# A change to a kernel

A Trainium2 kernel in raw Bass. Each change is traced through the code before it is run; then its result is given, and at the end why.

## The inputs

From the reference program:

~~~python
D_MODEL = 2048
BATCH = 1
SEQ = 256
DEPTH = 1
CHUNK = 64
N_META = 16
LEFT_PAD = CHUNK - N_META
Q_BLOCK = 128
MLA_HEADS = 16
Q_LORA = 512
KV_LORA = 512
QK_NOPE = 128
QK_ROPE = 64
V_HEAD = 128
MLA_WIDTH = MLA_HEADS * V_HEAD
MLA_SCALE = (QK_NOPE + QK_ROPE) ** -0.5
RET_HEADS = 8
RET_DK = 256
RET_DV = 256
RET_WIDTH = RET_HEADS * RET_DV
ROPE_BASE = 10000.0
IN_SIZES = (Q_LORA, KV_LORA, QK_ROPE, RET_HEADS * RET_DK, RET_HEADS * RET_DK, RET_WIDTH, RET_WIDTH, D_MODEL, D_MODEL)
IN_WIDTH = sum(IN_SIZES)
N_GROUPS = 4
EXPERTS_PER_GROUP = 8
N_EXPERTS = N_GROUPS * EXPERTS_PER_GROUP
TOP_K = 2
D_FF_EXPERT = 512
MOE_BLOCK = 128
ALPHA = (2.0 * DEPTH) ** 0.25
BETA = (8.0 * DEPTH) ** -0.25
LN_EPS = 1e-5
kernel_name = 'hybrid_mla_retention_hmoe_deepnorm'
_drawn_inputs = setup_inputs
def setup_inputs(seed: int = 0) -> dict:
    key = jax.random.key(seed)
    ks = jax.random.split(key, 24)
    f32 = jnp.float32
    def nrm(k, shape, scale):
        return jax.random.normal(k, shape, f32) * scale
    return {
        'x': nrm(ks[0], (BATCH, SEQ, D_MODEL), 1.0),
        'meta': nrm(ks[1], (N_META, D_MODEL), 1.0),
        'ln_in_g': 1.0 + nrm(ks[2], (D_MODEL,), 0.02),
        'ln_in_b': nrm(ks[3], (D_MODEL,), 0.02),
        'w_in': nrm(ks[4], (DEPTH, D_MODEL, IN_WIDTH), D_MODEL ** -0.5),
        'w_uq': nrm(ks[5], (DEPTH, Q_LORA, MLA_HEADS * (QK_NOPE + QK_ROPE)), Q_LORA ** -0.5),
        'w_ukv': nrm(ks[6], (DEPTH, KV_LORA, MLA_HEADS * (QK_NOPE + V_HEAD)), KV_LORA ** -0.5),
        'cq_g': 1.0 + nrm(ks[7], (DEPTH, Q_LORA), 0.02),
        'ckv_g': 1.0 + nrm(ks[8], (DEPTH, KV_LORA), 0.02),
        'ret_gn_g': 1.0 + nrm(ks[9], (DEPTH, RET_WIDTH), 0.02),
        'w_pa': nrm(ks[10], (DEPTH, MLA_WIDTH, D_MODEL), BETA * MLA_WIDTH ** -0.5),
        'w_pb': nrm(ks[11], (DEPTH, RET_WIDTH, D_MODEL), BETA * RET_WIDTH ** -0.5),
        'w_out': nrm(ks[12], (DEPTH, D_MODEL, D_MODEL), BETA * D_MODEL ** -0.5),
        'ln1_g': 1.0 + nrm(ks[13], (DEPTH, D_MODEL), 0.02),
        'ln1_b': nrm(ks[14], (DEPTH, D_MODEL), 0.02),
        'w_group': nrm(ks[15], (DEPTH, D_MODEL, N_GROUPS), D_MODEL ** -0.5),
        'b_group': nrm(ks[16], (DEPTH, N_GROUPS), 0.01),
        'w_expert': nrm(ks[17], (DEPTH, D_MODEL, N_EXPERTS), D_MODEL ** -0.5),
        'b_expert': nrm(ks[18], (DEPTH, N_EXPERTS), 0.01),
        'w1': nrm(ks[19], (DEPTH, N_EXPERTS, D_MODEL, D_FF_EXPERT), D_MODEL ** -0.5),
        'w3': nrm(ks[20], (DEPTH, N_EXPERTS, D_MODEL, D_FF_EXPERT), D_MODEL ** -0.5),
        'w2': nrm(ks[21], (DEPTH, N_EXPERTS, D_FF_EXPERT, D_MODEL), BETA * D_FF_EXPERT ** -0.5),
        'ln2_g': 1.0 + nrm(ks[22], (DEPTH, D_MODEL), 0.02),
        'ln2_b': nrm(ks[23], (DEPTH, D_MODEL), 0.02),
    }
def setup_inputs(seed=0):
    import zlib
    import numpy as np
    out = dict(_drawn_inputs(seed))
    spreads = {}
    factors = {'w_uq': 2.671,
     'cq_g': 8.0,
     'ckv_g': 8.0,
     'ret_gn_g': 32.166,
     'b_expert': 16.603,
     'ln2_g': 22.495,
     'ln2_b': 22.981,
     'b_group': 40.806}
    for name, (base, spread) in spreads.items():
        noise = np.random.default_rng([zlib.crc32(name.encode()), seed]).standard_normal(out[name].shape)
        drawn = base * np.exp(spread * noise) if base else spread * noise
        out[name] = __import__('jax').numpy.asarray(drawn.astype(out[name].dtype))
    for name, factor in factors.items():
        out[name] = (out[name] * factor).astype(out[name].dtype)
    return out
~~~

## The kernel

This version passes the check below. Parts that the changes do not touch are left out, as marked.

~~~python
from contextlib import ExitStack
import concourse.bass as bass
from concourse import mybir
F32 = mybir.dt.float32
F32R = mybir.dt.float32r
I32 = mybir.dt.int32
U32 = mybir.dt.uint32
ALU = mybir.AluOpType
ACT = mybir.ActivationFunctionType
AXX = mybir.AxisListType.X
P = 128
D_MODEL = 2048
# ... lines 13 to 38 left out
U = 2048
RING1 = 4
RING2 = 8
HELD = 4
# ... lines 43 to 53 left out
def need(eng, sem, value):
    if not isinstance(value, int) or value > 0:
# ... lines 56 to 68 left out
def moe_trunk(nc, ins, out):
# ... lines 70 to 72 left out
    def place(name, shape, at, dtype=F32):
        size = 4
        for s in shape[1:]:
            size *= s
        assert base + at + size <= end, (name, base + at + size, end)
        return nc.alloc_sbuf_tensor_at(name, shape, dtype, offset=base + at)
    def sem(name):
        return ctx.enter_context(nc.semaphore(name))
    with ctx:
        raw1 = place("raw1", [P, RING1, U], 0)
        wl = place("wl", [P, RING1, U], 0, F32R)
        wh = place("wh", [P, RING1, U], 65536, F32R)
# ... lines 85 to 129 left out
        st = place("st", [P, 2, 3 * P], R0 + 6144)
# ... lines 131 to 214 left out
        s_pv = sem("s_pv")
        s_oa = sem("s_oa")
        s_g = sem("s_g")
        s_m = sem("s_m")
        s_dec = sem("s_dec")
        s_sig = sem("s_sig")
        s_sil = sem("s_sil")
        s_vt = sem("s_vt")
        s_rkr = sem("s_rkr")
        s_rqr = sem("s_rqr")
        s_task = sem("s_task")
        s_vn = sem("s_vn")
        s_std = sem("s_std")
        s_on = sem("s_on")
        s_ob = sem("s_ob")
        s_mt = sem("s_mt")
        s_mth = sem("s_mth")
        s_mtl = sem("s_mtl")
        w_in, w_uq, w_ukv = ins["w_in"][0], ins["w_uq"][0], ins["w_ukv"][0]
        w_pa, w_pb, w_out = ins["w_pa"][0], ins["w_pb"][0], ins["w_out"][0]
        def rows(w, u, c0, width=512):
            return w[512 * u:512 * (u + 1), bass.ds(c0, width)].rearrange("(k p) n -> p k n", p=P)
        def unit_view(t, slot, width=512):
            return t[:, slot, 0:4 * width].rearrange("p (k n) -> p k n", k=4)
        CONSTS = [(lng[:, :], ins["ln_in_g"]), (lnb[:, :], ins["ln_in_b"]), (ones[:, :], ins["ones"])]
        LATE = [(cg[:, 0, :], ins["cq_g"]), (cg[:, 1, :], ins["ckv_g"]), (rot[:, :], ins["rot"]),
                (cos_a[:, :], ins["cos_a"]), (sin_a[:, :], ins["sin_a"]), (cos_b[:, :], ins["cos_b"]),
                (sin_b[:, :], ins["sin_b"]), (gng[:, :], ins["ret_gn_g"])]
        N_CONST, N_LATE = len(CONSTS), len(LATE)
        XR = (10, 22)
        X_SPLIT = [sum(y not in XR for y in range(x)) for x in range(25)]
        PAIRS = N_EXP // 2
        SCRATCH_ROWS = 2 * SEQ
        OUTSIDE = 4 * SCRATCH_ROWS
# ... lines 249 to 254 stand in the diff
        yt = place("yt", [P, KD, SEQ], 115712)
        hx = place("hx", [P, KF, 2 * SLOTS], 163840, F32R)
        hx2 = place("hx2", [P, KF, 2 * SLOTS], 131072, F32R)
        yall = place("yall", [P, D_MODEL], 165888)
        ln1g = place("ln1g", [P, D_MODEL], 191488)
        ln1b = place("ln1b", [P, D_MODEL], 183296)
        wr = place("wr", [P, KD, N_GROUPS + N_EXP], 199680)
        g1t = place("g1t", [P, KD], 201984)
        b1t = place("b1t", [P, KD], 202048)
        lgt = place("lgt", [N_GROUPS + N_EXP, SEQ], 199680)
        gwr = place("gwr", [P, KD, N_GROUPS + N_EXP], 202112)
        wsum = place("wsum", [P, 2, N_GROUPS + N_EXP], 204416)
        wsumb = place("wsumb", [P, 2, N_GROUPS + N_EXP], K0 + 3968)
        lraw = place("lraw", [P, TT, N_GROUPS + N_EXP], K0 + 4256)
        negmu = place("negmu", [P, TT], K0 + 4576)
        yrow = place("yrow", [P, TT, 2, D_MODEL], 32768)
        acc = yrow[:, :, 0, :]
        selt = place("selt", [P, SEQ], 133120)
        identr = place("identr", [P, P], 134144, F32R)
        evens = [place("even_hi", [P, D_MODEL], 174080, F32R), place("even_lo", [P, D_MODEL], 135168, F32R)]
        ln2g = place("ln2g", [P, D_MODEL], 196608)
        ln2b = place("ln2b", [P, D_MODEL], 65536 + 2 * 8192)
        M0 = 183296
        ab = place("ab", [P, 2, FF], M0)
        sg = place("sg", [P, 4 * SLOTS], M0 + 4096)
        hv = place("hv", [P, KF, SLOTS], M0 + 5120)
        zeros = place("zeros", [P, 4 * SLOTS], M0 + 5120)
        pg = place("pg", [P, TT, 2 * SLOTS], M0 + 11712, F32R)
        pd = place("pd", [P, TT, 2, 2 * SLOTS], M0 + 7168)
        wdc = place("wdc", [P, TT, 2, 2], M0 + 9216)
        wd = place("wd", [P, TT, N_EXP, 2], M0 + 9248)
        rk_ = place("rk_", [P, TT, N_EXP + 2], M0 + 9760)
        wt = place("wt", [P, TT, N_EXP], M0 + 10048)
        asg = place("asg", [P, TT, N_EXP], M0 + 10304)
# ... lines 289 to 299 left out
        before = place("before", [P, P], K0 + 3072)
# ... lines 301 to 321 left out
        s_xl1 = sem("s_xl1")
# ... lines 323 to 332 left out
        s_raw2 = [sem(f"s_raw2_{i}") for i in range(RING2)]
        s_wh2 = sem("s_wh2")
        s_wl2 = sem("s_wl2")
# ... lines 336 to 347 left out
        s_gt = sem("s_gt")
        s_xg = sem("s_xg")
        s_yc = sem("s_yc")
        s_yh = sem("s_yh")
        s_ye = [sem(f"s_ye{i}") for i in range(2)]
        s_scat = [sem(f"s_scat{i}") for i in range(2)]
        s_all = sem("s_all")
        s_zt = sem("s_zt")
        s_zs = sem("s_zs")
        s_st = sem("s_st")
        s_stc = sem("s_stc")
        s_own = sem("s_own")
        s_cmb = sem("s_cmb")
        s_yy = sem("s_yy")
        s_y = [sem(f"s_y{i}") for i in range(2 * TT)]
        s_ln2 = sem("s_ln2")
        s_fin = sem("s_fin")
        s_next = sem("s_next")
        s_l2 = sem("s_l2")
        s_acc = sem("s_acc")
        s_ln2b = sem("s_ln2b")
        s_sum = sem("s_sum")
        s_mean = sem("s_mean")
        s_sq2 = sem("s_sq2")
        s_res = sem("s_res")
        w1, w3, w2 = ins["w1"][0], ins["w3"][0], ins["w2"][0]
        def split_units(turn, x):
            return (24 - len(XR)) * (turn + x // 24) + X_SPLIT[x % 24] - 1
        def own_rows(par):
            return slice(SLOTS * par, SLOTS * (par + 1))
        def other_rows(par):
            return slice(SLOTS * (1 - par), SLOTS * (2 - par))
        def whole(turn, x):
            return x % 24 in XR or (isinstance(turn, int) and 24 * turn + x == 0)
        def slot2(x):
# ... lines 383 to 388 stand in the diff
            return [*range(4), *range(4, 20)] if first else [*range(-4, 20)]
        def step(x, first):
            return x if first and x < 4 else x + 4
        G_AT = (4, 6, 8, 10, 16, 18, 20, 22)
        FIRST_BANK = (7, 6, 5, 4, 3, 2, 1, 7)
        G_FIRST = (8, 9, 10, 11, 16, 18, 20, 22)
        LAST_BANK = (0, 1, 6, 7)
        FINAL_BANK = ((2, 3, 4, 5), LAST_BANK)
        routed = []
        def sync_experts(sp):
            def load(turn, x, src):
                n = 24 * turn + x if isinstance(turn, int) else None
                if n is not None and n < RING2:
                    if n < 4:
                        sp.wait_ge(s_ob, 2 * RET_PAIRS + 1)
                    else:
                        sp.wait_ge(s_wused, N_UNITS)
                else:
                    if n == RING2:
                        sp.wait_ge(s_zt, 1)
                        for r in range(SCRATCH_ROWS // P):
                            sp.dma_start(yscr[P * r:P * (r + 1), :].rearrange("p (b c) -> p b c", c=4 * SLOTS),
                                         zeros[:, :].unsqueeze(1).broadcast_to([P, KD // 2, 4 * SLOTS])).then_inc(s_zs, 16)
                        sp.wait_ge(s_h1, TT)
                        sp.wait_ge(s_lg, 1)
                        sp.dma_start(ln2g[:, :], ins["ln2_g"].broadcast_to([P, D_MODEL])).then_inc(s_ln2, 16)
                    done(sp, turn, x - RING2)
                sp.dma_start(unit_view(raw2, slot2(x)) if len(src.shape) == 3 else raw2[:, slot2(x), :],
                             src).then_inc(s_raw2[slot2(x)], 16)
            def up(turn, x, w, e):
                v = w[bass.ds(e, 1), :, :].rearrange("a (p k) n -> p (a k) n", p=P)
                for u in range(4):
                    load(turn, x + u, v[:, 4 * u:4 * u + 4, :])
            def down(turn, x, e):
# ... lines 423 to 436 left out
            def one_round(turn, rounds):
# ... lines 438 to 443 left out
                for t in range(TT):
                    for r in range(2):
                        if isinstance(turn, int):
# ... lines 447 to 475 left out
                pool.dma_start(dst[:, :], src.rearrange("a (k p) -> p (a k)", p=P),
                               allow_slow_non_contiguous=True).then_inc(s_c2, 16)
            nc.gpsimd.iota(tokm[:, :], [[P, TT]], -OUTSIDE, 1,
                           allow_small_or_imprecise_dtypes=True).then_inc(s_tok, 1)
        def pool_experts(pool):
            def scatter(filled, par):
                pool.wait_ge(s_h1, TT)
                pool.wait_ge(s_ye[par], filled)
                pool.indirect_dma_start(yscr[:, :], bass.IndirectOffsetOnAxis(dest[0:SLOTS, par:par + 1], 0),
                                        yall[own_rows(par), :], None, bounds_check=SCRATCH_ROWS - 1,
                                        oob_is_err=False).then_inc(s_scat[par], 16)
            def pairs(first, end):
                with pool.Fori(first, end) as p:
                    scatter(p, 0)
                    scatter(p, 1)
            pool.wait_ge(s_h1, TT)
            nc.gpsimd.memset(zeros[:, :], 0.0).then_inc(s_zt, 1)
            pool.wait_ge(s_zs, 16 * (SCRATCH_ROWS // P))
            def rows_there(rounds):
                for par in range(2):
                    pool.wait_ge(s_scat[par], 16 * PAIRS * rounds - 16)
                if not isinstance(rounds, int):
                    pool.wait_ge(s_used2, 24 * PAIRS * rounds - 4)
                nc.gpsimd.tensor_tensor(marks[:, 5:6], half[:, 0:1], half[:, 0:1], ALU.mult).then_inc(s_all, 1)
            pairs(1, PAIRS)
            pool.wait_ge(s_nx, 1)
            more = pool.value_load(nxi[0:1, 0:1], min_val=0, max_val=ROUNDS - 1)
            rows_there(1)
            with pool.If(more > 0):
                with pool.Fori(0, more) as r:
                    pairs(PAIRS * (r + 1), PAIRS * (r + 2))
                    rows_there(r + 2)
        def scalar_experts(act):
            def hi(turn, x):
# ... lines 510 to 520 stand in the diff
                                     ps[:, bank or 7 - q % 2, :].rearrange("p (k a c) -> p k a c", k=2, a=2),
                                     ACT.Copy).then_inc(s_xg, 1)
            def copy_up(turn, x, j, v):
                done(act, turn, x)
                need(act, s_hm, j)
                nc.scalar.activation(ab[:, v, :], ps[:, v, :], ACT.Copy).then_inc((s_ac, s_bc)[v], 1)
            def sigmoid(j):
                act.wait_ge(s_hm, j + 1)
                nc.scalar.activation(sg[:, :], ps[:, 6, 0:4 * SLOTS], ACT.Sigmoid).then_inc(s_sg, 1)
            def outputs(turn, x, j, par, before_):
                done(act, turn, x)
                need(act, s_scat[par], 16 * before_)
                r = own_rows(par)
                nc.scalar.activation(yall[r, :].rearrange("p (b c) -> p b c", b=4), ps[r, 2:6, :],
                                     ACT.Copy, scale=wsc[r, par:par + 1]).then_inc(s_yc, 1)
            def last_outputs(turn):
                for c in range(2):
                    b = LAST_BANK[2 * c]
                    if c == 0:
                        done(act, turn, 23)
                        need(act, s_scat[1], 16 * turn)
                    h = slice(D_MODEL // 2 * c, D_MODEL // 2 * (c + 1))
                    r = own_rows(1)
                    nc.scalar.activation(yall[r, h].rearrange("p (b c) -> p b c", b=2), ps[r, b:b + 2, :],
                                         ACT.Copy, scale=wsc[r, 1:2]).then_inc((s_yh, s_yc)[c], 1)
            def pair(turn, par, first=False, early=None, last=False, rounds=None):
                for x in body(first):
                    k = step(x, first)
                    if k == 11:
# ... lines 550 to 556 stand in the diff
                    if k == 9 and early:
                        early()
                    if k == 0 and not first:
                        sigmoid(2 * turn - 1)
                    if k == 3:
                        copy_up(turn, x, 2 * turn, 0)
                    if k == 7 and not first:
                        outputs(turn, x, 2 * turn - 1, 1, turn - 1)
                    if k == 12 and not early:
                        sigmoid(2 * turn)
                    if k == 15:
                        copy_up(turn, x, 2 * turn + 1, 0)
                    if k == (23 if last else 19):
                        outputs(turn, x, 2 * turn, 0, turn)
                    if k == 20 and last:
                        sigmoid(2 * turn + 1)
                    if k == 10 and last:
                        act.wait_ge(s_st, rounds)
                        nc.scalar.activation(identr[:, :], ident[:, :], ACT.Copy)
                        nc.scalar.activation(selt[:, :], ps[:, 7, 0:SEQ], ACT.Copy, scale=1.0 / ALPHA).then_inc(s_stc, 1)
                    if k in (1, 10) and last:
                        nc.scalar.activation(evens[k == 1][:, :].rearrange("q (p k) -> q k p", k=KD),
                                             (xh1, xl1)[k == 1][:, 1, :, :].bitcast(F32), ACT.Copy).then_inc(s_own, 1)
                    for q in range(8):
                        if k == (G_FIRST if first else G_AT)[q] and not last:
                            gathered(turn + 1, 1 - par, q)
            def one_round(turn, rounds, early=None):
                if not early:
                    for q in range(8):
                        gathered(turn, 0, q)
                    for x in range(HELD):
                        hi(turn, x)
                pair(turn, 0, first=True, early=early)
                pair(turn + 1, 1)
                with act.Fori(1, PAIRS // 2 - 1) as i:
                    pair(turn + 2 * i, 0)
                    pair(turn + 2 * i + 1, 1)
                pair(turn + PAIRS - 2, 0)
                pair(turn + PAIRS - 1, 1, last=True, rounds=rounds)
                last_outputs(turn + PAIRS - 1)
            def weights_exp():
                for n in range(2):
                    act.wait_ge(s_r1, n + 1)
                    dst = eg if n == 0 else ex
                    nc.scalar.activation(dst[:, :, :], dst[:, :, :], ACT.Exp).then_inc(s_r2, 1)
            hi(0, 1)
            for t in range(TT):
# ... lines 604 to 613 stand in the diff
            with act.If(more > 0):
                with act.Fori(0, more) as r:
                    one_round(PAIRS * (r + 1), r + 2)
            act.wait_ge(s_acc, 1)
            nc.scalar.activation(yrow[:, 0, 1, :], acc[:, 0, :], ACT.Identity, accum_out=mv[:, 0, 0:1]).then_inc(s_sum, 1)
            act.wait_ge(s_mean, 1)
            nc.scalar.activation(yrow[:, 0, 1, :], acc[:, 0, :], ACT.Square, bias=negmu[:, 0:1],
                                 accum_out=mv[:, 0, 1:2]).then_inc(s_sq2, 1)
        def vector_experts(dve, own):
            for t in range(TT):
                s = nc.vector.bn_aggr(mv[:, t, :], bst[:, t, :, :].rearrange("p a b -> p (a b)"))
            own.after(s)
            nc.vector.tensor_scalar_add(var[:, 0:2], mv[:, 0:2, 1], EPS).then_inc(s_var, 1)
            own.after(nc.vector.tensor_scalar_mul(negmu[:, :], mv[:, 0:2, 0], -1.0))
            dve.wait_ge(s_c2, 16 * 12)
            dve.wait_ge(s_yt, 4)
            for t in range(TT):
                s = nc.vector.scalar_tensor_tensor(mrg[:, t, :], mrg[:, t, :], negmu[:, t:t + 1], ln1g[:, :],
                                                   ALU.add, ALU.mult)
            own.after(s)
            dve.wait_ge(s_rstd, 2 * RET_PAIRS + 4)
            def stream(t):
                nc.vector.scalar_tensor_tensor(mrg[:, t, :], mrg[:, t, :], rstd[:, t:t + 1], ln1b[:, :], ALU.mult,
                                               ALU.add).then_inc(s_h1, 1)
            def stream_rest(t):
                dve.wait_ge(s_xh1, t + 1)
                nc.vector.tensor_tensor(xl1[:, t, :, :], mrg[:, t, :].rearrange("q (p k) -> q k p", k=KD),
                                        xh1[:, t, :, :].bitcast(F32), ALU.subtract).then_inc(s_xl1, 1)
            def lo(turn, x):
# ... lines 643 to 649 stand in the diff
            def b3(v, n):
                return v.unsqueeze(2).broadcast_to([P, TT, n])
            def first_max(values, n, oh, tmp, top):
                own.after(nc.vector.tensor_reduce(top, values, AXX, ALU.max))
                own.after(nc.vector.tensor_tensor(tmp, values, b3(top, n), ALU.is_ge))
                own.after(nc.vector.scalar_tensor_tensor(tmp, tmp, -64.0, order[:, 0:n].unsqueeze(1).broadcast_to([P, TT, n]),
                                                         ALU.mult, ALU.add))
                own.after(nc.vector.tensor_reduce(top, tmp, AXX, ALU.min))
                own.after(nc.vector.tensor_tensor(oh, tmp, b3(top, n), ALU.is_equal))
            G, E = N_GROUPS, N_EXP
            dve.wait_ge(s_lg, 1)
            for t in range(TT):
                s = nc.vector.scalar_tensor_tensor(lraw[:, t, :], wsumb[:, 0, :], negmu[:, t:t + 1],
                                                   ps[:, 1, (G + E) * t:(G + E) * (t + 1)], ALU.mult, ALU.add)
            own.after(s)
            routed.append(own.count)
            begun = own.count
            for t in range(TT):
                s = nc.vector.scalar_tensor_tensor(lg[:, t, :], lraw[:, t, :], rstd[:, t:t + 1], wsumb[:, 1, :],
                                                   ALU.mult, ALU.add)
            own.after(s)
            gl, el = lg[:, :, 0:G], lg[:, :, G:G + E]
            own.after(nc.vector.tensor_tensor(r1[:, :, 0:G], gl, brt[:, 0:G].unsqueeze(1).broadcast_to([P, TT, G]), ALU.add))
            first_max(r1[:, :, 0:G], G, ohg[:, :, :], r2[:, :, 0:G], rs[:, 0:2])
            own.after(nc.vector.tensor_scalar(gmask[:, :, :], ohg[:, :, :], -1.0, 1e30, ALU.add, ALU.mult))
            own.after(nc.vector.tensor_tensor(r1[:, :, :], el, brt[:, G:G + E].unsqueeze(1).broadcast_to([P, TT, E]), ALU.add))
            r14 = r1[:, :, :].rearrange("p t (g e) -> p t g e", g=G)
            own.after(nc.vector.tensor_tensor(r14, r14, gmask[:, :, :].unsqueeze(3).broadcast_to([P, TT, G, PER_GROUP]), ALU.add))
            first_max(r1[:, :, :], E, oh1[:, :, :], r2[:, :, :], rs[:, 8:10])
            own.after(nc.vector.scalar_tensor_tensor(r1[:, :, :], oh1[:, :, :], -4e30, r1[:, :, :], ALU.mult, ALU.add))
            first_max(r1[:, :, :], E, oh2[:, :, :], r2[:, :, :], rs[:, 8:10])
            routed.extend(range(begun + 1, own.count))
            nc.vector.tensor_tensor(asg[:, :, :], oh1[:, :, :], oh2[:, :, :], ALU.add).then_inc(s_asg, 1)
            dve.wait_ge(s_asg, 1)
# ... lines 684 to 699 left out
            for x in range(HELD):
# ... lines 701 to 781 left out
            def pair(turn, p, first=False, early=None, last=False):
                for x in body(first):
# ... lines 784 to 791 left out
                    if k == 13 and early:
                        hidden(2 * turn, 0, turn)
                    lo(turn, x + HELD)
                    if k in (3, 10) and early:
                        early[k == 10]()
# ... lines 797 to 802 left out
                    if k == 12 and not early:
# ... lines 804 to 806 left out
            def one_round(turn, rounds, early=None):
                if not early:
                    gather_matrix(turn, 0)
                    for x in range(HELD):
                        lo(turn, x)
                pair(turn, 0, first=True, early=early)
                if early:
# ... lines 814 to 821 left out
                return more if early else None
            more = one_round(0, 1, early=(exponents, combine_weights))
# ... lines 824 to 870 left out
        def tensor_experts(pe, turn_stream, logits):
            for j in range(4):
                turn_stream(j)
            def keep_warm(count, bank=4):
                for _ in range(count):
                    nc.tensor.matmul(ps[:, bank, 0:P], ones[:, :], ident[:, :], start=True, stop=True, skip_group_check=True)
# ... lines 877 to 890 left out
            nc.tensor.matmul(ps[:, 7, 0:N_EXP], ones[:, :], asg[:, 0, :], start=True, stop=False)
            nc.tensor.matmul(ps[:, 7, 0:N_EXP], before[:, :], asg[:, 1, :], start=False, stop=True).then_inc(s_rank, 1)
            def gather(g, q, *waits):
                pe.wait_ge(s_pg, g + 1)
                for s, v in waits:
                    need(pe, s, v)
                need(pe, s_xg, 8 * g + max(q - 1, 0))
                bank = ps[:, 7 - q % 2, :].rearrange("p (k a h s) -> p k a h s", k=2, a=2, h=2)
                for b in range(2):
                    for h, src in enumerate((xh1, xl1)):
                        for t in range(TT):
                            m = nc.tensor.matmul(bank[:, b, :, h, :], src[:, t, 2 * q + b, :],
                                                 pg[:, t, :].rearrange("p (a s) -> p a s", a=2),
                                                 start=t == 0, stop=t == 1, skip_group_check=True)
                m.then_inc(s_gt, 1)
            def first_gather(q, h, tiles_):
                bank = ps[:, FIRST_BANK[q], :].rearrange("p (k a h s) -> p k a h s", k=2, a=2, h=2)
                for b in range(2):
                    for t in tiles_:
                        m = nc.tensor.matmul(bank[:, b, :, h, :], (xh1, xl1)[h][:, t, 2 * q + b, :],
                                             pg[:, t, :].rearrange("p (a s) -> p a s", a=2),
                                             start=t == 0, stop=t == 1, skip_group_check=True)
                if h and tiles_[-1] == TT - 1:
                    m.then_inc(s_gt, 1)
            def unit(turn, x, pairs_, start, stop):
                raw = whole(turn, x)
                if raw:
                    pe.wait_ge(s_raw2[slot2(x)], landed2(turn, x))
                else:
                    pe.wait_ge(s_wl2, split_units(turn, x) + 1)
                one = len({id(a[0]) for a in pairs_}) == 1
                for i, (o, s, c) in enumerate(pairs_):
                    st, sp_ = (start and (i == 0 or not one)), (stop and (i == 3 or not one))
                    if raw:
# ... lines 925 to 931 stand in the diff
            def up(turn, x, u, v, par, a):
                o = ps[:, v, :]
                unit(turn, x, [(o, xg[:, par, 4 * u + k, a, :], 512 * k) for k in range(4)], u == 0, u == 3)
            def down(turn, x, c, banks=(2, 3, 4, 5), of=hx):
                unit(turn, x, [(ps[:, banks[nb], :], of[:, c, :], 512 * nb) for nb in range(4)], c == 0, c == 3)
            def mix(turn, j, a, *waits):
                pe.wait_ge(s_ac, j + 1)
                pe.wait_ge(s_bc, j + 1)
                pe.wait_ge(s_pd, turn + 1)
                for s, v in waits:
                    need(pe, s, v)
                for v in range(2):
                    for f in range(KF):
                        c = SLOTS * (4 * v + f)
                        nc.tensor.matmul(ps[:, 6, c:c + SLOTS], ab[:, v, P * f:P * (f + 1)], fold[:, :],
                                         start=True, stop=True, skip_group_check=True)
                for t in range(TT):
                    m = nc.tensor.matmul(ps[:, 7, 0:2], pd[:, t, a, :], wdc[:, t, a, :], start=t == 0, stop=t == 1,
                                         skip_group_check=True)
                m.then_inc(s_hm, 1)
            def pair(turn, par, first=False, early=False, last=False, rounds=None):
                for x in body(first):
                    k = step(x, first)
                    j = 2 * turn
                    if early and k < 4:
                        pe.wait_ge(s_xg, 2 * k + 2)
                    elif k == 0:
                        pe.wait_ge(s_xg, 8 * turn + 8)
                    if k == 0:
                        need(pe, s_ac, j)
                    if early and k == 8:
                        pe.wait_ge(s_mxr, 1)
                        nc.tensor.transpose(ps[0:1, 5, 0:P], rs[:, 18:19], ident[:, :]).then_inc(s_mxt, 1)
                    if k == 16 and early:
# ... lines 966 to 989 left out
                    if early and k == 0:
                        for q in range(2, 7):
                            first_gather(q, 1, (1,))
                    if early and k == 1:
# ... lines 994 to 998 left out
                    if k == (14 if early else 12):
# ... lines 1000 to 1013 left out
            def stream_back(t):
                for c in range(4):
                    for h, src in enumerate((xh1, xl1)):
                        nc.tensor.matmul(ps[:, FINAL_BANK[t][c], :], identr[:, :],
                                         evens[h][:, 512 * c:512 * (c + 1)] if t else
                                         src[:, t, :, 32 * c:32 * (c + 1)].rearrange("q k p -> q p k"),
                                         start=h == 0, stop=False, skip_group_check=True)
            def last_pair_back(t):
                for c in range(4):
                    nc.tensor.matmul(ps[:, FINAL_BANK[t][c], :], selt[:, P * t:P * (t + 1)], yall[:, 512 * c:512 * (c + 1)],
                                     start=False, stop=True, skip_group_check=True).then_inc(s_cmb, 1)
            def one_round(turn, rounds, early=False):
                if not early:
                    for q in range(8):
                        gather(turn, q)
                pair(turn, 0, first=True, early=early)
# ... lines 1030 to 1052 left out
            for t in range(TT):
                keep_warm(8 if t else 3, 0)
                pe.wait_ge(s_xl1, t + 1)
                for q in range(2 if t else 7):
                    first_gather(q, 1, (t,))
            one_round(0, 1, early=True)
# ... lines 1059 to 1070 left out
        def _(sp):
            def load(n, turn, dst, src):
                need(sp, s_wused, n - RING1 + 1 + 4 * turn if n >= RING1 or not isinstance(turn, int) or turn else 0)
# ... lines 1074 to 1095 left out
            for g in range(MLA_PAIRS):
# ... lines 1097 to 1101 left out
                for to, at, width in ((0, 0, head), (head + ROPE, head, NOPE), (head, head + NOPE, ROPE)):
                    sp.dma_start(dst[:, :, to:to + width], src[:, :, at:at + width]).then_inc(s_raw[n % RING1], 16)
# ... lines 1104 to 1126 left out
        def _(act):
            def hi(n, turn=0):
                landed = 16 * (n // RING1 + 1 + turn + more_loads(n))
                act.wait_ge(s_raw[n % RING1], landed)
                need(act, s_wused, n - RING1 + 1 + 4 * turn if n >= RING1 else 0)
                c = 4 * unit_width(n)
                nc.scalar.activation(wh[:, n % RING1, 0:c], raw1[:, n % RING1, 0:c], ACT.Copy).then_inc(s_wh, 1)
# ... lines 1134 to 1138 left out
            def latents(j, last):
# ... lines 1140 to 1142 left out
                nc.scalar.activation(clat[:, j, :, c:LT], ps[:, b:b + 4, c:LT], ACT.Copy)
# ... lines 1144 to 1148 left out
            def latent_hi(j, count):
                act.wait_ge(s_cn, KR * count)
                c = LAT_C0[j]
                nc.scalar.activation((cqh, ckh)[j][:, :, c:LT], csq[:, j, :, c:LT], ACT.Copy).then_inc(s_ch, 1)
            def key_copy(g):
                act.wait_ge(s_wused, N_KV + g + 1)
                b = 4 * (g % 2)
                nc.scalar.activation(kn[:, 2 * g:2 * g + 2, :], ps[:, b:b + 2, 0:LT], ACT.Copy).then_inc(s_kc, 1)
            def query_copy(g):
                act.wait_ge(s_wused, N_Q + g + 1)
                b = 2 * (g % 4)
                nc.scalar.activation(qro[:, 2 * g + 1, :], ps[:, b + 1, 0:SEQ], ACT.Copy).then_inc(s_qc, 1)
                nc.scalar.activation(qn[:, 2 * g:2 * g + 2, :], ps[:, b, :].rearrange("p (a q) -> p a q", a=2),
                                     ACT.Copy).then_inc(s_qc, 1)
# ... lines 1163 to 1170 left out
            def transposed(h):
                act.wait_ge(s_pt, h + 1)
                need(act, s_pv, h - 1)
                nc.scalar.activation(pt[:, h % 2, :], ps[:, 4 + h % 2, 0:3 * P], ACT.Copy)
                nc.scalar.activation(ptm[0:2 * N_META, h % 2, :], ps[0:2 * N_META, 6 + h % 2, SEQ:2 * SEQ],
                                     ACT.Copy).then_inc(s_ptc, 1)
# ... lines 1177 to 1187 left out
            nc.scalar.activation(grow[:, :], ps[0:2 * KD, 7, 0:P], ACT.Copy).then_inc(s_gc0, 1)
            for c in range(2):
# ... lines 1190 to 1192 left out
                nc.scalar.activation(wh[:, 0, U // 2 * c:U // 2 * (c + 1)], raw1[:, 0, U // 2 * c:U // 2 * (c + 1)],
                                     ACT.Copy).then_inc((s_wh0, s_wh)[c], 1)
# ... lines 1195 to 1197 left out
            hi(1)
            affine(4)
            affine(5)
            hi(2)
            affine(6)
            affine(7)
            for n in range(N_GA):
# ... lines 1205 to 1210 left out
                if n == N_KV:
                    act.wait_ge(s_wused, N_KR + 1)
                    nc.scalar.activation(krt[:, :], ps[:, 4, 0:LT], ACT.Copy).then_inc(s_krc, 1)
# ... lines 1214 to 1218 left out
                if n:
                    hi(n + 2)
# ... lines 1221 to 1227 left out
            for i in range(H_MLA + 2):
                if i == 0:
                    query_copy(MLA_PAIRS - 1)
                hi(N_GA + i + 2)
# ... lines 1232 to 1237 left out
            for n in range(N_PA + 2, N_RET):
                hi(n + 2)
            act.wait_ge(s_zero, 1)
            def values(g, x):
                act.wait_ge(s_task, 10 * g + x + 1)
                if x < 2:
                    nc.scalar.activation(vn[:, x, :], ps[:, 6 + x, :], ACT.Copy).then_inc(s_vn, 1)
                else:
                    nc.scalar.activation(vnm[0:N_META, :], ps[0:N_META, 6, :], ACT.Copy).then_inc(s_vn, 1)
# ... lines 1247 to 1249 left out
            def retention(turn, first=False):
                for k in range(16):
                    hi(N_RET + k + 2, 4 * turn)
                    if k == 12:
                        act.wait_ge(s_wused, N_RET + 12 + 16 * turn)
                        act.wait_ge(s_rqr, turn + 1)
                        nc.scalar.activation(vt[:, :, :], ps[:, 2:6, 0:LT], ACT.Copy).then_inc(s_vt, 1)
# ... lines 1257 to 1260 left out
            def gates(turn, first=False):
                for k in range(8):
# ... lines 1263 to 1265 left out
                    hi(N_GB + k + 2, 2 * turn)
# ... lines 1267 to 1276 left out
            for b in range(KD):
                act.wait_ge(s_mt, b + 1)
                nc.scalar.activation(oth[:, b, :], ps[:, b % 8, 0:SEQ], ACT.Copy).then_inc(s_mth, 1)
            def turned(j):
                act.wait_ge(s_yt, j + 1)
                act.wait_ge(s_rd, 4)
                nc.scalar.activation(yt[:, 4 * j:4 * j + 4, :],
                                     ps[:, 2 * j:2 * j + 2, :].rearrange("p b (k q) -> p (b k) q", k=2),
                                     ACT.Copy).then_inc(s_ytc, 1)
            for k in range(14):
                hi(N_OUT + k + 2)
# ... lines 1288 to 1290 left out
            nc.scalar.activation(lgt[:, :], ps[0:N_GROUPS + N_EXP, 0, 0:SEQ], ACT.Copy).then_inc(s_lgc, 1)
            scalar_experts(act)
        @block.vector
        def _(dve):
# ... lines 1295 to 1327 left out
            for c in range(2):
# ... lines 1329 to 1331 left out
                h = slice(U // 2 * c, U // 2 * (c + 1))
# ... lines 1333 to 1486 left out
            def scores(g, x):
                dve.wait_ge(s_task, 10 * g + 4 + x)
                if x < 2:
                    d = decay[:, bass.ds(2 * g + x, 1), :].squeeze(1)
                    b = 7 - x
                    nc.vector.tensor_tensor(st[:, x, 0:2 * P], ps[:, b, 0:2 * P], d, ALU.mult)
                    nc.vector.tensor_tensor(st[:, x, 2 * P:3 * P], ps[:, b, 2 * P:3 * P], d[:, 0:P],
# ... lines 1494 to 1648 left out
        def _(pe):
            def t_unit(n, turn, u, banks, c0=0, width=LT, ready=None, turned=None):
# ... lines 1651 to 1654 left out
                for k in range(4):
# ... lines 1656 to 1659 left out
                    for b, (bank, col, opens) in enumerate(banks):
                        c = 512 * k + P * b
                        for j, (w, s) in enumerate(((wh, hth), (wh, htl), (wl, hth))):
                            m = nc.tensor.matmul(ps[:, bank, col:col + width], w[:, n % RING1, c:c + P],
                                                 s[:, 4 * u + k, c0:c0 + width],
                                                 start=opens and u == 0 and k == 0 and j == 0,
                                                 stop=u == 3 and k == 3 and j == 2, skip_group_check=True)
# ... lines 1667 to 1670 left out
            def n_unit(n, turn, u, bank, srcs, c0, between=None):
                sh, sl = srcs
                need(pe, s_wl, n + 1 + 4 * turn)
                for k in range(4):
                    if k and between:
                        between(4 * u + k - 1)
                    for t in range(TT):
                        c = c0 + P * t
                        for j, (s, w) in enumerate(((sh, wh), (sh, wl), (sl, wh))):
                            m = nc.tensor.matmul(ps[:, bank + t, :], s[:, 4 * u + k, c:c + P],
                                                 w[:, n % RING1, 512 * k:512 * (k + 1)],
                                                 start=u == 0 and k == 0 and j == 0,
                                                 stop=u == 3 and k == 3 and j == 2, skip_group_check=True)
# ... lines 1684 to 1701 left out
            for _ in range(20):
                nc.tensor.matmul(ps[:, 6, 0:P], ident[:, :], ident[:, :], start=True, stop=True, skip_group_check=True)
# ... lines 1704 to 1711 left out
            for _ in range(8):
                nc.tensor.matmul(ps[:, 6, 0:P], ident[:, :], ident[:, :], start=True, stop=True, skip_group_check=True)
# ... lines 1714 to 1743 left out
            def values(g):
# ... lines 1745 to 1749 left out
                for col, c, opens in ((0, X0, True), (2 * VH, X1, False)):
                    for k in range(4):
                        for j, (s, w) in enumerate(((ckh, w4[0]), (ckh, w4[1]), (ckl, w4[0]))):
                            nc.tensor.matmul(ps[:, bank, col:col + 2 * VH], s[:, k, c:c + P],
                                             w[:, k, :, NOPE:NOPE + VH],
                                             start=opens and k == 0 and j == 0, stop=k == 3 and j == 2,
                                             skip_group_check=True)
                if g == 0:
                    pe.wait_ge(s_ckm, 1)
                for k in range(4):
                    for j, w in enumerate(w4):
                        m = nc.tensor.matmul(ps[0:2 * N_META, bank + 1, 0:2 * VH], ckm[:, k, :],
                                             w[:, k, :, NOPE:NOPE + VH], start=k == 0 and j == 0,
                                             stop=k == 3 and j == 1, skip_group_check=True)
                m.then_inc(s_wused, 1)
            def queries(g):
# ... lines 1766 to 1773 left out
                for b, col, opens, part in ((0, 0, True, 0), (0, SEQ, False, 2), (1, 0, True, 1)):
                    for k in range(4):
                        c = 384 * k + P * part
                        for j, (w, s) in enumerate(((wh, cqh), (wh, cql), (wl, cqh))):
                            m = nc.tensor.matmul(ps[:, bank + b, col:col + SEQ], w[:, n % RING1, c:c + P], s[:, k, X0:LT],
                                                 start=opens and k == 0 and j == 0, stop=k == 3 and j == 2,
                                                 skip_group_check=True)
                m.then_inc(s_wused, 1)
            def rotate(g):
                pe.wait_ge(s_qc, 2 * g + 1)
                nc.tensor.matmul(ps[:, 2 * (g % 4) + 1, SEQ:2 * SEQ], rot[:, :], qro[:, 2 * g + 1, :], start=True,
                                 stop=True, skip_group_check=True).then_inc(s_rotd, 1)
            def attend(h):
# ... lines 1787 to 1790 left out
                for t, (c0, kt) in enumerate(((0, KT0), (KT0, KT1))):
                    q = slice(P * t, P * (t + 1))
                    o = ps[:, 4 + h % 2, c0:c0 + kt]
                    nc.tensor.matmul(o, qn[:, h, q], kn[:, h, 0:kt], start=True, stop=False, skip_group_check=True)
                    m = nc.tensor.matmul(o, qro[:, 2 * g, q], kr[:, a, 0:kt], start=False, stop=True, skip_group_check=True)
# ... lines 1796 to 1808 left out
            def weigh(h):
# ... lines 1810 to 1813 left out
                nc.tensor.matmul(o, vx[:, 0, v], pt[:, h % 2, 0:SEQ], start=True, stop=False, skip_group_check=True)
                nc.tensor.matmul(o, vm[:, v], ptm[:, h % 2, :], start=False, stop=False, skip_group_check=True)
                nc.tensor.matmul(o[:, P:SEQ], vx[:, 1, v], pt[:, h % 2, SEQ:3 * P], start=False, stop=True,
                                 skip_group_check=True).then_inc(s_pv, 1)
# ... lines 1818 to 1884 left out
            def ret_scores(g, a):
# ... lines 1886 to 1891 left out
                for c0, w, q0, key in ((0, SEQ, 0, X0), (SEQ, P, P, X1)):
                    for d in range(2):
                        m = nc.tensor.matmul(ps[:, 7 - a, c0:c0 + w], rk[:, a, d, key:key + P], rq[:, a, d, q0:SEQ],
                                             start=d == 0, stop=d == 1, skip_group_check=True)
                m.then_inc(s_task, 1)
            def ret_meta_scores(g):
                pe.wait_ge(s_std, 3 * g + 1)
                for a in range(2):
                    for d in range(2):
                        m = nc.tensor.matmul(ps[0:N_META, 7, SEQ * a:SEQ * (a + 1)], rk[:, a, d, 0:X0],
                                             rq[:, a, d, :], start=d == 0, stop=d == 1, skip_group_check=True)
                m.then_inc(s_task, 1)
            def retain(g, a):
                pe.wait_ge(s_std, 3 * g + 3)
                v = slice(DK * a, DK * (a + 1))
                for t in range(TT):
                    o = ps[:, 6 + a, DK * t:DK * (t + 1)]
                    nc.tensor.matmul(o, stm[:, a, P * t:P * (t + 1)], vnm[:, v], start=True, stop=False,
                                     skip_group_check=True)
                    m = nc.tensor.matmul(o, st[:, a, P * t:P * (t + 1)], vn[:, 0, v], start=False, stop=t == 0,
                                         skip_group_check=True)
                m = nc.tensor.matmul(o, st[:, a, 2 * P:3 * P], vn[:, 1, v], start=False, stop=True,
                                     skip_group_check=True)
# ... lines 1915 to 1974 left out
            def logits(j):
                pe.wait_ge(s_ytc, j + 1)
                for b in range(4 * j, 4 * j + 4):
                    m = nc.tensor.matmul(ps[0:N_GROUPS + N_EXP, 0, 0:SEQ], gwr[:, b, :], yt[:, b, :],
                                         start=b == 0, stop=b == KD - 1, skip_group_check=True)
                if j == 3:
                    m.then_inc(s_lgt, 1)
            for j in range(4):
# ... lines 1983 to 1985 left out
                for u in range(4):
                    n = N_OUT + 4 * j + u
                    pe.wait_ge(s_wl, n + 1)
                    for k in range(4):
                        for t in range(TT):
                            for s, w in ((oth, wh), (oth, wl), (otl, wh)):
                                m = nc.tensor.matmul(ps[:, bank + t, :], s[:, 4 * u + k, P * t:P * (t + 1)],
                                                     w[:, n % RING1, 512 * k:512 * (k + 1)],
                                                     start=u == 0 and k == 0 and s is oth and w is wh,
                                                     stop=u == 3 and k == 3, skip_group_check=True)
# ... lines 1996 to 2062 left out
~~~

## The check

Each version is built for the chip and then run in the instruction-level simulator with its race detector on. The run must end, and the outputs must be finite and agree with the reference within bounds. A version can fail by a data race, a semaphore race, a deadlock, NaN or inf, wrong values, a read of memory that it has not written, or a refusal by the build. The simulator fills memory that was never written with NaN and refuses most reads of bytes that still belong to an earlier tile.

## Change 1, to the kernel above

~~~diff
--- before.py
+++ after.py
@@ -249,6 +249,7 @@
         raw2 = place("raw2", [P, RING2, U], 0)
         wl2 = place("wl2", [P, RING2, U], 0, F32R)
         wh2 = place("wh2", [P, HELD, U], 65536, F32R)
+        wh_e = {n: place(f"wh_e{n}", [P, U], at, F32R) for n, at in ((5, 155648), (6, 165888), (7, 174080))}
         xh1 = place("xh1", [P, TT, KD, P], 98304, F32R)
         xl1 = place("xl1", [P, TT, KD, P], 114688, F32R)
         xg = place("xg", [P, 2, KD, 2, 2 * SLOTS], 131072, F32R)
@@ -383,6 +384,10 @@
             return (x + 4) % RING2
         def landed2(turn, x):
             return 16 * (24 // RING2 * turn + (x + 4) // RING2 + (slot2(x) >= 4))
+        def aside(turn, x):
+            return isinstance(turn, int) and 24 * turn + x in wh_e
+        def wh_of(turn, x):
+            return wh_e[x][:, :] if aside(turn, x) else wh2[:, x % HELD, :]
         def done(eng, turn, x):
             eng.wait_ge(s_used2, 24 * turn + x + 1)
         def body(first):
@@ -510,11 +515,13 @@
                 if whole(turn, x):
                     return
                 act.wait_ge(s_raw2[slot2(x)], landed2(turn, x))
-                if isinstance(turn, int) and 24 * turn + x <= HELD:
+                if isinstance(turn, int) and 24 * turn + x < RING2:
                     act.wait_ge(s_wused, N_UNITS)
+                    if 24 * turn + x in (6, 7):
+                        act.wait_ge(s_xl1, x - 5)
                 else:
                     done(act, turn, x - HELD)
-                nc.scalar.activation(wh2[:, x % HELD, :], raw2[:, slot2(x), :], ACT.Copy).then_inc(s_wh2, 1)
+                nc.scalar.activation(wh_of(turn, x), raw2[:, slot2(x), :], ACT.Copy).then_inc(s_wh2, 1)
             def gathered(g, par, q, bank=None):
                 act.wait_ge(s_gt, 8 * g + q + 1)
                 nc.scalar.activation(xg[:, par, 2 * q:2 * q + 2, :, :],
@@ -550,7 +557,7 @@
                         copy_up(turn, x, 2 * turn, 1)
                     if k == (19 if last else 23):
                         copy_up(turn, x, 2 * turn + 1, 1)
-                    if x + HELD != HELD or not early:
+                    if x + HELD not in (4, 5, 6, 7) or not early:
                         hi(turn, x + HELD)
                     if k == 14 and early:
                         sigmoid(2 * turn)
@@ -604,10 +611,13 @@
                 act.wait_ge(s_h1, t + 1)
                 nc.scalar.activation(xh1[:, t, :, :], mrg[:, t, :].rearrange("q (p k) -> q k p", k=KD),
                                      ACT.Copy).then_inc(s_xh1, 1)
-            for x in (2, 3, 4):
+            for x in (2, 3, 4, 5):
                 hi(0, x)
             for q in range(8):
                 gathered(0, 0, q, FIRST_BANK[q])
+                if q == 1:
+                    for x in (6, 7):
+                        hi(0, x)
             one_round(0, 1, early=weights_exp)
             act.wait_ge(s_nx, 1)
             more = act.value_load(nxi[0:1, 0:1], min_val=0, max_val=ROUNDS - 1)
@@ -643,7 +653,7 @@
                 if whole(turn, x):
                     return
                 dve.wait_ge(s_wh2, split_units(turn, x) + 1)
-                nc.vector.tensor_tensor(wl2[:, slot2(x), :], raw2[:, slot2(x), :], wh2[:, x % HELD, :].bitcast(F32),
+                nc.vector.tensor_tensor(wl2[:, slot2(x), :], raw2[:, slot2(x), :], wh_of(turn, x).bitcast(F32),
                                         ALU.subtract).then_inc(s_wl2, 1)
             for t in range(TT):
                 stream(t)
@@ -925,7 +935,7 @@
                         m = nc.tensor.matmul(o, s.bitcast(F32), raw2[:, slot2(x), c:c + 512], start=st, stop=sp_,
                                              skip_group_check=True)
                     else:
-                        nc.tensor.matmul(o, s, wh2[:, x % HELD, c:c + 512], start=st, stop=False, skip_group_check=True)
+                        nc.tensor.matmul(o, s, wh_of(turn, x)[:, c:c + 512], start=st, stop=False, skip_group_check=True)
                         m = nc.tensor.matmul(o, s, wl2[:, slot2(x), c:c + 512], start=False, stop=sp_,
                                              skip_group_check=True)
                 m.then_inc(s_used2, 1)
~~~

### Trace

**1. The hunks in order.**
- Hunk 1: three new F32R tiles `wh_e[5]`, `wh_e[6]`, `wh_e[7]`, each `[P, U]`, at 155648, 165888 and 174080. No new semaphore.
- Hunk 2: `aside` and `wh_of` choose `wh_e[x]` or `wh2[:, x % HELD, :]`.
- Hunk 3: ACT's `hi` covers n < 8 by `s_wused`, adds an `s_xl1` wait for units 6 and 7, and writes through `wh_of`. Waits removed for n = 5, 6, 7: `done(act, 0, 1)`, `done(act, 0, 2)`, `done(act, 0, 3)`.
- Hunk 4: the early pair skips `hi` for units 4 to 7.
- Hunk 5: ACT's prologue does units 2 to 5, then 6 and 7 after `gathered` q = 1.
- Hunks 6 and 7: DVE's `lo` and PE's `unit` read `wh_of`.

**2. Bytes of the new tiles.** U = 2048 fp32 gives 8192 B each.
- `wh_e5`: 155648..163840.
- `wh_e6`: 165888..174080.
- `wh_e7`: 174080..182272.

`ab [P,2,FF]` is 4096 B and `sg` is 1024 B, so SLOTS = 64. `xg` is 2·16·2·128·4 = 32768 B, 131072..163840; parity 1 starts at 147456 with 1024 B per k, so `wh_e5` lies exactly over `xg` parity 1, k = 8..15. `hx` is 4·128·4 = 2048 B, 163840..165888, between the tiles and untouched. `wh_e6` equals `yall`, `wh_e7` equals `even_hi`. `M0` and `ln1b` start at 183296, above all three. No tile raises the top address, so space closes at once.

**3. Indexing of `wh_of`.** Can `wh_e[x]` be reached with a wrong x? `aside` needs an int turn and 24·turn + x in {5, 6, 7}. Turn 0 gives x = 5, 6, 7. Turn 1 would need x = -19..-17, and `body` starts at -4. In `Fori` and in later rounds the turn is no int, so `wh2` is used. All three engines use the same function, so they agree. The result is a 2-D AP in both arms; `[:, c:c + 512]` on an AP has its like in `d[:, 0:P]`. Operands remain F32R in SBUF starting at partition 0, and DVE's two SBUF inputs start in the same quadrant. Legal.

**4. Order and count of `s_wh2`.** `lo` waits `split_units(turn, x) + 1`. For x = 5, X_SPLIT[5] = 5, so the wait is 5 - 1 + 1 = 5; units 1 to 5 make five increments. For x = 7 the wait is 7. ACT's order is `hi(0,1)`, then 2, 3, 4, 5, then 6, 7, then in the early pair x = 4 gives 8, x = 5 gives 9, x = 6 gives 10 (whole, returns), x = 7 gives 11, up to 23 at x = 19. Each unit is converted once and in order. A later round has `early` None, so `x + HELD not in (4, 5, 6, 7) or not early` still converts 4 to 7 there. One in-order engine increments, so no semaphore race appears.

**5. The source, `raw2`.** Units 5, 6, 7 use slots 1, 2, 3. `landed2(0, 5)` = 16·(0 + 9//8 + 0) = 16, likewise for 6 and 7. SP issues n = 4..7 after `s_wused` reaches `N_UNITS`, before the `n == RING2` branch, so `s_zt` does not hold them. Slot 1 is reloaded for unit 13 after `done(sp, 0, 5)`; PE's unit 5 waited for `lo`, which waited for `hi`. Closed.

**6. `wh2` reuse.** Unit 4 takes `wh2` slot 0, free because unit 0 is whole. Units 1, 2, 3 hold slots 1, 2, 3. Next, unit 8 waits `done(act, 0, 4)`, unit 9 (slot 1) waits for unit 5, and unit 11 (slot 3) for unit 7. All are later than the last reader of the slot. Unit 12 in slot 0 waits for unit 8. Closed.

**7. `wh_e5` against `xg` parity 1.** Could `gathered(1, 1, 4)` overwrite it before unit 5 is used? G_FIRST[4] = 16, so in the first pair x = 12. Before that, at x = 5, ACT ran `hi(0, 9)`, which waits `s_used2` ≥ 6, unit 5 finished on PE. PE's unit 5 waited for `s_wl2`, so DVE's read is past too. q = 0..3 at steps 8..11 write k = 0..7 only, 147456..155648. The prologue `gathered(0, 0, q)` writes parity 0, below 147456. No overlap in time.

**8. `wh_e5` against earlier tenants.** `hi(0, 5)` is issued after the loop with `act.wait_ge(s_h1, t + 1)` for both t and after `s_wused` ≥ `N_UNITS`. So the projection units have finished and DVE's normalisation is through. Placements in lines 85 to 129 and 289 to 299 are left out; a routing scratch there cannot be excluded, but the printed routing tiles are at `M0` and `K0` offsets, and the `M0` ones lie above.

**9. `wh_e6` and `wh_e7` against earlier tenants.** Waits `x - 5` are 1 and 2. `stream_rest(t)` reads `mrg[:, t, :]` and raises `s_xl1`; it is the last printed reader of that row, after ACT's `xh1` copy (`s_xh1`). `mrg`'s address is left out; rows of 8192 B at 165888 and 174080 would match the two waits one to one. Even if both rows were otherwise placed, `hi(0, 6)` comes after `gathered(0, 0, 1)`, whose `s_gt` ≥ 2 follows PE's `s_xl1` ≥ 2 wait. So both `mrg` rows are dead by then. For `hi(0, 5)` only `s_h1` is known, and 155648 matters only if `mrg` reaches it; unseen.

**10. `wh_e6` and `wh_e7` against later tenants.** First `yall` write: `outputs(0, x, 0, 0, 0)` at k = 19, x = 15, with `done(act, 0, 15)`. Unit 6 is long finished. `even_hi` is written only at k = 10 of the last pair. Closed.

**11. Could ACT now wait for ever?** At q = 1 ACT pauses for units 6 and 7, which need DMA, `s_wused` and `s_xl1` ≥ 2. All are met without a further ACT action: `s_xl1` needs `s_xh1`, raised earlier in ACT's program. PE's unit 0 waits `s_xg` ≥ 2, given before the pause. `lo(0, 1..3)` needs `s_wh2` from units 1 to 3, earlier still. No cycle.

**12. Removed waits.** Did `done(act, 0, 1..3)` protect anything else on ACT? The next ACT act on unit results is `copy_up(0, 3, 0, 0)`, with its own `done(act, 0, 3)`. The prologue `gathered` reads wait on `s_gt`. The earlier `lo(0, 5)` writes `wl2` slot 1, the same bytes as the landed `raw2` slot 1, with no other user. Nothing lost.

**13. Weighing.** No fault stands. The riskiest access is ACT's write of `wh_e5` over half of `xg` parity 1; `hi(0, 9)` with `done(act, 0, 5)` orders the later overwrite, and `s_h1` with `s_wused` the earlier tenants. The remaining doubt is placements in left-out lines. The forecast is a pass.

Verdict before the run: it passes the check (chance of passing: 87 in 100).

### Result

The version passed the check.

## Why change 1 passed

A near version failed with a data race:

~~~text
RaceCondition: Single-core race (core 0)
WRITE(xg_131) without proper synchronization with prior op READ(wh_e5_126) which is PE instruction #6476, but this WRITE is only synchronized with PE instructions through #6475.
Prior Instruction I-11728 :  PE Matmult wait:S[s_wl2]>=5 out=[dt.float32@ps_set+512:[[4096, 128], [1, 512]]] in=[dt.float32r@wh_e5_126_set:[[2048, 128], [1, 512]], dt.float32r@xg_131_set+1024:[[8192, 128], [1, 128]]] start_tensor_calc=False stop_tensor_calc=False tile_size=(128, 128) tile_position=(0, 0) 
[cut]
~~~

From that version to this one:

~~~diff
--- before.py
+++ after.py
@@ -250,5 +250,5 @@
         wl2 = place("wl2", [P, RING2, U], 0, F32R)
         wh2 = place("wh2", [P, HELD, U], 65536, F32R)
-        wh_e = {n: place(f"wh_e{n}", [P, U], at, F32R) for n, at in ((5, 147456), (6, 155648), (7, 165888))}
+        wh_e = {n: place(f"wh_e{n}", [P, U], at, F32R) for n, at in ((5, 155648), (6, 165888), (7, 174080))}
         xh1 = place("xh1", [P, TT, KD, P], 98304, F32R)
         xl1 = place("xl1", [P, TT, KD, P], 114688, F32R)
@@ -518,6 +518,6 @@
                 if isinstance(turn, int) and 24 * turn + x < RING2:
                     act.wait_ge(s_wused, N_UNITS)
-                    if 24 * turn + x == 7:
-                        act.wait_ge(s_xl1, 1)
+                    if 24 * turn + x in (6, 7):
+                        act.wait_ge(s_xl1, x - 5)
                 else:
                     done(act, turn, x - HELD)
@@ -616,6 +616,7 @@
             for q in range(8):
                 gathered(0, 0, q, FIRST_BANK[q])
-            for x in (6, 7):
-                hi(0, x)
+                if q == 1:
+                    for x in (6, 7):
+                        hi(0, x)
             one_round(0, 1, early=weights_exp)
             act.wait_ge(s_nx, 1)
~~~

The easiest place to break is `wh_e[5]`, which borrows half of `xg` parity 1 while the first pair is already filling that parity. At 155648 it covers k = 8..15. Only `gathered(1, 1, q)` with q = 4..7 writes there, and `G_FIRST` puts q = 4 at step 16, x = 12. By then ACT has run `hi(0, 9)` at x = 5, whose `done(act, turn, x - HELD)` waits for `s_used2` ≥ 6, so unit 5 has finished on PE.

The near version placed the tile at 147456, over k = 0..7. There q = 0 writes at step 8, x = 4, when ACT's latest `done` is the one in `hi(0, 8)`, covering units 0 to 4 only. The message's reader waits `S[s_wl2]>=5` and reads `xg_131_set+1024`, which is the first matmul of unit 5. The write was ordered only through the instruction just before it. The message does not name q. From the code it is likely q = 0, because q = 1 at x = 5 already follows `hi(0, 9)`.

The deciding rule comes from the code and the message: a borrowed tile's last reader must be ordered before the owner's write, here by a wait. `wh_e[6]` and `wh_e[7]` are converted after `s_xl1` reaches 1 and 2, and later overwritten only after their units have finished.

On a chip. No chip run of this version is shown, and a pass in the simulator leaves that open.

The trace in hindsight. The forecast was right. Step 7 decided it: it put `wh_e5` over k = 8..15, timed q = 4 at x = 12 and closed it with `hi(0, 9)`; the near run fits that reasoning. Step 8 has one false line: "the printed routing tiles are at `M0` and `K0` offsets". `wr` is at 199680, `gwr` at 202112 and `wsum` at 204416; all lie above the new tiles, so its conclusion stands. Steps 8 and 9 leaned on left-out placements, among them the address of `mrg`. The pass shows that the simulator's race detector found no conflict there.

To carry over. When a tile is laid over half of a double buffer, find the first write into exactly those bytes and check that its engine has already waited for the borrowed tile's last reader. A shift by half the buffer can change which wait comes first.
